# A change to a kernel

A Trainium2 kernel in Tile. Each change is traced through the code before it is run; then its result is given, and at the end why.

## The inputs

From the reference program:

~~~python
D_MODEL = 1024
BATCH = 1
SEQ = 256
DEPTH = 1
N_MEM = 256
EPS = 1e-6
GLA_HEADS = 4
GLA_DK = D_MODEL // 16
GLA_DV = D_MODEL // 8
GLA_RANK = 16
GLA_GATE_NORMALIZER = 16.0
GLA_CHUNK = 64
MOBA_HEADS = 4
MOBA_DH = D_MODEL // 16
MOBA_BLOCK = 256
MOBA_TOPK = 3
MOBA_QBLOCK = 128
MEM_HEADS = 4
MEM_DH = D_MODEL // 16
GLA_QK_W = GLA_HEADS * GLA_DK
GLA_V_W = GLA_HEADS * GLA_DV
MOBA_W = MOBA_HEADS * MOBA_DH
MEM_W = MEM_HEADS * MEM_DH
D_MIX = GLA_V_W + MOBA_W + MEM_W
IN_SPLITS = (GLA_QK_W, GLA_QK_W, GLA_V_W, GLA_V_W, GLA_RANK, MOBA_W, MOBA_W, MOBA_W, MEM_W)
D_IN = sum(IN_SPLITS)
N_GROUPS = 4
EXPERTS_PER_GROUP = 8
N_EXPERTS = N_GROUPS * EXPERTS_PER_GROUP
MOE_TOPK = 2
MOE_FF = D_MODEL // 2
MOE_BLOCK = 128
DEPTH_2 = 2
N_MIXERS = 2
N_ATTN_LAYERS = (DEPTH_2 + 1) // 2
N_SSM_LAYERS = DEPTH_2 // 2
HEAD_DIM = 64
N_HEADS = D_MODEL // (2 * HEAD_DIM)
Q_BLOCK = 128
REL_BUCKETS = 32
REL_MAX_DIST = 128
GROUP_CH = 16
GROUPS = D_MODEL // GROUP_CH
SSM_STATE = 64
def setup_inputs(seed=0):
    out = dict(first_inputs(seed))
    for name, value in second_inputs(seed + 1).items():
        if name != "x":
            out[name + "_2"] = value
    return out
def setup_inputs(seed=0):
    import zlib
    import numpy as np
    out = dict(_drawn_inputs(seed))
    spreads = {}
    factors = {'mem_norm_g': 8.0,
     'gla_out_norm_g': 22.44,
     'moba_q_norm_g': 31.181,
     'moba_k_norm_g': 27.407,
     'mem_q_norm_g': 8.0,
     'mem_k_norm_g': 8.0,
     'b_router_group': 51.615,
     'b_router_expert': 24.718,
     'ssm_lam_re_2': 200.0,
     'ssm_c_re_2': 123.528,
     'ssm_c_im_2': 124.536,
     'ssm_b_glu_2': 64.0,
     'b_gla_gk': 3.259,
     'ffn_norm_g': 7.601,
     'attn_subln_g_2': 43.768,
     'ssm_lam_im_2': 33.328,
     'ssm_log_dt_2': 37.248,
     'ssm_b_re_2': 45.736,
     'ssm_b_im_2': 45.584,
     'norm_g_2': 8.0,
     'attn_lam_2': 8.0,
     'rel_bias_2': 5.897,
     'ple_w_gate_2': 3.753}
    for name, (base, spread) in spreads.items():
        noise = np.random.default_rng([zlib.crc32(name.encode()), seed]).standard_normal(out[name].shape)
        drawn = base * np.exp(spread * noise) if base else spread * noise
        out[name] = jnp.asarray(drawn.astype(out[name].dtype))
    for name, factor in factors.items():
        out[name] = (out[name] * factor).astype(out[name].dtype)
    return out
~~~

## The kernel

This version passes the check below. Parts that the changes do not touch are left out, as marked.

~~~python
import math
from contextlib import nullcontext
import numpy as np
import concourse.bass as bass
from concourse import mybir
F32 = mybir.dt.float32
F32R = mybir.dt.float32r
BF = mybir.dt.bfloat16
I32 = mybir.dt.int32
AF = mybir.ActivationFunctionType
OP = mybir.AluOpType
AX = mybir.AxisListType
P = 128
# ... lines 14 to 36 left out
    same = (q // 64) == (k // 64)
# ... lines 38 to 53 left out
    off, at, parts = {}, 0, []
# ... lines 55 to 61 left out
    off, at, parts = {}, 0, []
# ... lines 63 to 127 left out
    at = []
# ... lines 129 to 175 left out
class Build:
# ... lines 177 to 181 left out
        V = self.nc.vector
# ... lines 183 to 199 left out
        V.scalar_tensor_tensor(t, t, RS_B, t, op0=OP.add, op1=OP.mult)
        V.scalar_tensor_tensor(w, t, RS_C, w, op0=OP.add, op1=OP.mult)
# ... lines 202 to 206 left out
        V.scalar_tensor_tensor(w, t, 1.5, w, op0=OP.add, op1=OP.mult)
        return w
    def squares(self, halves):
        ss = self.sm.tile([P, 2], F32, name="ss2", tag="ss2", bufs=4)
        for h in range(2):
            self.last = self.nc.scalar.activation(self.junk[:, 0:512], halves[h], AF.Square, accum_out=ss[:, h:h + 1])
# ... lines 213 to 234 left out
    def mm3(self, ps, act, ak, w, wk, c0, c1, first, last, pin=lambda i: i):
# ... lines 236 to 240 left out
        pin(nc.tensor.matmul(ps, lo[:, ak, :], whi[:, c0:c1], start=False, stop=last))
# ... lines 242 to 271 left out
    def bcast_row(self, pool, src_row, n, tag, bufs=None, eng=None):
# ... lines 273 to 275 left out
    def pool(self, name, bufs=1, side="left"):
# ... lines 277 to 281 left out
    def run(self):
        nc, tc, a = self.nc, self.tc, self.a
        from contextlib import ExitStack
        with ExitStack() as es:
# ... lines 286 to 296 left out
            with self.pool("prm") as prm:
# ... lines 298 to 307 left out
                with self.pool("mo") as mo:
                    self.mo = mo
# ... lines 310 to 328 left out
    def block1(self):
# ... lines 330 to 374 left out
        nc.scalar.add_instruction(mybir.InstLoadActFuncSet(act_func_set_id=6, name=nc.get_next_instruction_name(), ins=[], outs=[]))
# ... lines 376 to 403 left out
        def evac(pss, scale, tag, bufs, fn=AF.Copy):
# ... lines 405 to 412 left out
        def block(b):
# ... lines 414 to 417 left out
            with self.tc.issue_after(self.his[-3].ins if b < 4 else self.exp.ins):
# ... lines 419 to 478 left out
    def block1_out(self):
# ... lines 480 to 485 left out
        def part(t, hh, w, k, first, last):
            self.mm3(pss[t][hh], act[t], k, w, k % 2, hh * 512, hh * 512 + 512, first, last)
# ... lines 488 to 563 left out
        nc, b1, sm, V = self.nc, self.b1, self.sm, self.nc.vector
# ... lines 565 to 658 left out
        nc, b1, sm, V = self.nc, self.b1, self.sm, self.nc.vector
# ... lines 660 to 687 left out
        nc, b1, sm, V = self.nc, self.b1, self.sm, self.nc.vector
# ... lines 689 to 710 left out
            on = b1.tile([P, 512], F32, name="on", tag="tmp", bufs=3)
# ... lines 712 to 720 left out
    def moe(self):
        nc, mo = self.nc, self.mo
        tc, L, rs, V = self.tc, self.L, self.rs, self.nc.vector
        self.rp["d"] = mo
        self.prefetch(0, RINGS)
        def T(n, shape, dt=F32):
            return mo.tile([P] + shape, dt, name=n)
# ... lines 728 to 765 left out
        def one_hot(gr, ts=(0, 1), o=None):
            o = o or mo.tile([P, 2, 4, CAP], F32, name="OH", tag="OH", bufs=1)
# ... lines 768 to 772 left out
        zero = mo.tile([32, 256], BF, name="zero", tag="slk", bufs=2)
# ... lines 774 to 776 left out
        wz = mo.tile([P, 1024], BF, name="wz", tag="yhi", bufs=2)
# ... lines 778 to 797 left out
        slots, g = T("slots", [2, 32]), T("g", [2, 2])
        def slot_values():
# ... lines 800 to 807 left out
            ss = mo.tile([P, 4, P], F32, name="sl", tag="yhi", bufs=2)
            gs = mo.tile([P, 4, 2, 32], F32, name="gr", tag="yhi", bufs=2)
# ... lines 810 to 821 left out
        xg = mo.tile([P, 8, CAP], F32, name="xg1", tag="ylo", bufs=2)
        for h in range(2):
            gained(xg[:, 4 * h:4 * h + 4, :], pg1[:, 128 * h:128 * h + 128], 4 * h, CAP)
        def gather_steps(oh_of, n, x):
            xg = mo.tile([P, 8, n], F32, name="xg", tag="ylo" if n == CAP else "xg",
                         bufs=2 if n == CAP else 1)
            for half in range(2):
# ... lines 829 to 832 left out
                xt = mo.tile([P, 512], F32, name="xt", tag="yhi", bufs=2)
# ... lines 834 to 843 left out
        def gather(oh_of, n, x):
            xg = mo.tile([P, 8, n], F32, name="xg", tag="ylo" if n == CAP else "xg",
                         bufs=2 if n == CAP else 1)
            xt = []
            for half in range(2):
# ... lines 849 to 852 left out
                xt.append(mo.tile([P, 512], F32, name="xt", tag="yhi", bufs=2))
# ... lines 854 to 863 left out
        def expert(units, xg, s0, ohT, cols, acc, mid=None):
# ... lines 865 to 874 left out
            sg = mo.tile([P, P], F32, name="sg", tag="slk", bufs=2)
# ... lines 876 to 878 left out
            if mid:
                next(mid)
            pt = self.tpt("hidT")
            nc.tensor.transpose(pt[:, 0:P], hid, self.ident)
            hT = mo.tile([P, P], F32, name="hidT", tag="slk", bufs=2)
            V.tensor_copy(hT, pt[:, 0:P])
            oT = ohT()
            ys = []
            for hh in range(2):
                pd = self.mmt("pd")
                u = units(4 + hh).rearrange("p (k c) -> p k c", k=4)
                for j in range(4):
                    nc.tensor.matmul(pd[32 * j:32 * j + 32, :], hT[:, 32 * j:32 * j + 32], u[:, j, :],
                                     start=True, stop=True, skip_group_check=True)
                yhi = mo.tile([P, 512], F32R, name="yhi", tag="yhi", bufs=2)
                ylo = mo.tile([P, 512], F32R, name="ylo", tag="ylo", bufs=2)
                self.hilo(yhi, ylo, pd, gcol)
                ys.append((yhi, ylo))
            def add(hh):
                for t in range(2):
                    o, first, last = acc(t, hh)
                    nc.tensor.matmul(o, oT[:, t * P:(t + 1) * P], ys[hh][0], start=first, stop=False)
                    nc.tensor.matmul(o, oT[:, t * P:(t + 1) * P], ys[hh][1], start=False, stop=last)
                    if first and last:
                        xs = self.x[t][:, hh * 512:(hh + 1) * 512]
                        V.tensor_tensor(xs, xs, o, OP.add)
            if mid:
                next(mid)
            add(0)
            if mid:
                for _ in mid:
                    pass
                self.late = lambda: add(1)
            else:
                add(1)
            return ys[1][1]
        def main_ohT(e):
            po = self.tpt("ohT")
            for t in range(2):
                nc.tensor.matmul(po[:, t * P:(t + 1) * P], posb[:, t, e:e + 1].to_broadcast([P, P]), self.identb,
                                 start=True, stop=True)
            oT = mo.tile([P, 256], F32R, name="oT", tag="oT", bufs=1)
            V.tensor_scalar(oT, po[:, 0:256], self.C("slotp"), None, op0=OP.is_equal)
            return oT
        posb = T("posb", [2, 32], BF)
        V.tensor_copy(posb, pos)
        cmax = T("cmax", [1])
        V.tensor_reduce(cmax, pr[:, 64:96], AX.X, OP.max)
        cnt = T("cnt", [32])
        V.tensor_copy(cnt, pr[:, 64:96])
        cnti = T("cnti", [1], I32)
        V.tensor_copy(cnti, cmax)
        macc = [[self.acc(f"macc{t}{h}") for h in range(2)] for t in range(2)]
        self.late = None
        check = 27
        for e in range(NE):
            if e == NE - 1:
                for p in self.rstack[::-1]:
                    p.__exit__(None, None, None)
                self.hlB = self.pool("hlB", HL, "right")
                self.hl = self.hlB.__enter__()
            s0 = CAP * (e % 4)
            if e < check or e > check + 2:
                self.prefetch(6 * e, RINGS, None, 6 * check + 13 if e < check else 6 * NE)
            def cols():
                if e == 0:
                    slot_values()
                return slots[:, 1, e:e + 1], slots[:, 0, e:e + 1]
            def mid():
                for xg_ in gather_steps(lambda t: OH[:, t].rearrange("p e s -> p (e s)"), P, self.x):
                    xgs.append(xg_)
                    yield
            xgs = []
            y = expert(lambda i: self.units[6 * e + i], xg, s0,
                       lambda: main_ohT(e), cols, lambda t, h, e=e: (macc[t][h], e == 0, e == NE - 1),
                       mid() if e == 0 else None)
            if e == 0:
                xg = xgs[-1]
            elif e % 4 == 3 and e < NE - 1:
                OH = one_hot(e // 4 + 1)
# ... lines 959 to 967 stand in the diff
                done = self.dr.tile([1, 16], F32, name="done")
                with tc.issue_after(nc.sync.dma_start(done, y[0:1, 0:16].bitcast(F32)).ins):
                    self.prefetch(6 * e + 6, RINGS)
        for hh in range(2):
            for t in range(2):
                xs = self.x[t][:, hh * 512:(hh + 1) * 512]
                V.tensor_tensor(xs, xs, macc[t][hh], OP.add)
    def overflow(self, cnt, cmax, pos, oh, g, gather, expert):
        nc, tc, a, mo, V = self.nc, self.tc, self.a, self.mo, self.nc.vector
        nr = 256 // CAP
        flag = mo.tile([P, nr, NE], I32, name="flag", tag="OH", bufs=1)
        for r in range(nr):
            V.tensor_scalar(flag[:, r, :], cnt, float(CAP * r) + 0.5, None, op0=OP.is_gt)
        nrt = mo.tile([P, 1], F32, name="nrt")
        nri = mo.tile([P, 1], I32, name="nri")
        V.memset(nrt, 0.0)
        for r in range(nr):
            V.scalar_tensor_tensor(nrt, cmax, float(CAP * r) + 0.5, nrt, op0=OP.is_gt, op1=OP.add)
        V.tensor_copy(nri, nrt)
        Ga = mo.tile([P, 2, NE + 1], F32, name="Ga")
        for t in range(2):
            V.tensor_scalar(Ga[:, t, 0:NE], oh[0][:, t, :], g[:, 0, t:t + 1], None, op0=OP.mult)
            V.scalar_tensor_tensor(Ga[:, t, 0:NE], oh[1][:, t, :], g[:, 1, t:t + 1], Ga[:, t, 0:NE],
                                   op0=OP.mult, op1=OP.add)
            V.tensor_copy(Ga[:, t, NE:NE + 1], self.rs[t])
        xs = self.dr.tile([P, 2048], F32, name="xsave")
        for t in range(2):
            nc.sync.dma_start(xs[:, t * D:(t + 1) * D], self.x[t])
        ec = mo.tile([P, 1], F32, name="ec")
        rc = mo.tile([P, 1], F32, name="rc")
        V.memset(rc, 0.0)
        flat = flag.rearrange("p r e -> p (r e)")
        rounds = nc.values_load(nri[0:1, 0:1], min_val=0, max_val=nr)
        with tc.For_i(1, rounds, 1) as r:
            V.tensor_scalar(rc, rc, float(CAP), None, op0=OP.add)
            V.memset(ec, -1.0)
            with tc.For_i(0, NE, 1) as e:
                V.tensor_scalar(ec, ec, 1.0, None, op0=OP.add)
                fl = nc.values_load(flat[0:1, bass.ds(r * NE + e, 1)], min_val=0, max_val=1)
                with tc.If(fl > 0):
                    sel = mo.tile([P, NE], F32, name="osel")
                    V.tensor_scalar(sel, self.C("w32"), ec, float(-NE), op0=OP.add, op1=OP.add)
                    V.tensor_scalar(sel, sel, 0.0, None, op0=OP.is_equal)
                    ohr, q = [], mo.tile([P, NE], F32, name="oq")
                    pgs = self.mmt("opgs")
                    po = self.tpt("ooh")
                    for t in range(2):
                        pe = mo.tile([P, 1], F32, name=f"ope{t}")
                        V.tensor_tensor(q, sel, pos[:, t, :], OP.mult)
                        V.tensor_reduce(pe, q, AX.X, OP.add)
                        V.tensor_scalar(pe, pe, rc, -1.0, op0=OP.subtract, op1=OP.add)
                        of = mo.tile([P, P], F32, name="ohf", tag="slk", bufs=2)
                        V.tensor_scalar(of, self.C("slot4"), pe, None, op0=OP.is_equal)
                        nc.tensor.matmul(pgs[:, 0:NE + 1], of, Ga[:, t, :], start=t == 0, stop=t == 1)
                        nc.tensor.transpose(po[:, t * P:(t + 1) * P], of, self.ident)
                        ohr.append(of)
                    gcol = mo.tile([P, 1], F32, name="ogc")
                    rcol = mo.tile([P, 1], F32, name="orc")
                    V.tensor_tensor(q, sel, pgs[:, 0:NE], OP.mult)
                    V.tensor_reduce(gcol, q, AX.X, OP.add)
                    V.tensor_copy(rcol, pgs[:, NE:NE + 1])
                    oT = mo.tile([P, 256], F32R, name="ooT", tag="oT", bufs=1)
                    V.tensor_copy(oT, po[:, 0:256])
                    xo = self.load(xs)
                    xg = gather(lambda t: ohr[t][:, 0:CAP], CAP, [xo[:, t * D:(t + 1) * D] for t in range(2)])
                    units = [self.load(a["moe"][bass.ds(e, 1), i].rearrange("o p c -> (o p) c")) for i in range(6)]
                    expert(units.__getitem__, xg, 0, lambda: oT, lambda: (rcol, gcol),
                           lambda t, hh: ((self.mmt if t else self.tpt)("oacc"), True, True))
    att_v, att_qk = (0, 6), (2, 4, 8, 10)
    def block2(self):
        nc, tc, wk = self.nc, self.tc, self.wk
        o2 = self.off["p2"]
        n2 = max(e for _, e in o2.values())
        prm = wk.tile([P, n2], F32, name="prm2")
        nc.gpsimd.dma_start(prm, self.a["p2"])
        def p2(n):
            s, e = o2[n]
            return prm[:, s:e]
        self.p2 = p2
        with self.pool("s5p") as self.sp:
            self.ffn(0, 0, 0, self.s5_prep())
# ... lines 1049 to 1072 left out
    def add_normed(self, t, halves, grow, half=0, last=False):
        nc, tc = self.nc, self.tc
        with self.tc.issue_after(self.last.ins) if t == 1 else nullcontext():
# ... lines 1076 to 1082 left out
        for h in range(2):
            with tc.issue_after(r_) if h and not last else nullcontext():
                w = gained(1) if h else w0
            xs = self.x[t][:, h * 512:h * 512 + 512]
            r_ = nc.vector.scalar_tensor_tensor(xs, w, r, xs, op0=OP.mult, op1=OP.add).ins
            if last:
                nc.sync.dma_start(self.out[t * P:(t + 1) * P, h * 512:h * 512 + 512], xs)
        if not last:
# ... lines 1091 to 1097 left out
    def ffn(self, f, l, n0, hook=None):
        nc, wk, a = self.nc, self.wk, self.a
        if f == 0:
            act, rs = [], []
            for t in range(2):
                act.append(self.to_T(self.x[t], self.gains(l, n0)))
                with self.tc.issue_after(self.hi.ins):
# ... lines 1105 to 1149 left out
        with self.tc.issue_after(self.act.ins):
# ... lines 1151 to 1174 left out
        V = nc.vector
# ... lines 1176 to 1302 left out
    def ple_proj(self, l, tiles, ps, pin=lambda i: i):
# ... lines 1304 to 1343 left out
        V = self.nc.vector
# ... lines 1345 to 1348 left out
        V.tensor_scalar(n, r, 1.4426950408889634, 12582912.0, op0=OP.mult, op1=OP.add)
# ... lines 1350 to 1353 left out
        V.tensor_scalar(q, r, co[8], co[7], op0=OP.mult, op1=OP.add)
# ... lines 1355 to 1358 left out
        V.tensor_scalar(r.bitcast(I32), n, 8388608.0, None, op0=OP.mult)
# ... lines 1360 to 1362 left out
        V = nc.vector
# ... lines 1364 to 1398 left out
        def cmul(dr, di, xr, xi, yr, yi, u, w, V=V):
# ... lines 1400 to 1431 left out
        V.tensor_scalar(WI, WI, sgn, None, op0=OP.mult)
# ... lines 1433 to 1476 left out
        V = nc.vector
# ... lines 1478 to 1545 left out
    def s5(self):
        nc, tc, a, wk = self.nc, self.tc, self.a, self.wk
        V = nc.vector
        with tc.tile_pool(name="ssm", bufs=1) as sp:
# ... lines 1550 to 1639 left out
            def out(q, lhs, m, last):
                for k in range(4):
                    for j in range(4):
                        i = 4 * k + j
                        pin(nc.tensor.matmul(po[q][32 * j:32 * j + 32, k * P:(k + 1) * P], lhs(k, j),
                                             m[k // 2][:, i % 8 * P:(i % 8 + 1) * P], start=False, stop=last,
# ... lines 1646 to 1743 left out
            def some(ks, passes, first=False, last=False):
                for t in range(2):
                    todo = [(k, p) for k in ks for p in passes]
                    for k, (x, y) in todo:
                        pin(nc.tensor.matmul(ps0[t], act[t][x][:, k, :], w0[k][y], start=first and (k, (x, y)) == todo[0],
                                             stop=last and (k, (x, y)) == todo[-1]))
# ... lines 1750 to 1754 left out
            some((1, 3, 5, 7), with_hi + with_lo, last=True)
# ... lines 1756 to 1807 left out
~~~

## The check

Each version is built for the chip and then run in the instruction-level simulator with its race detector on. The run must end, and the outputs must be finite and agree with the reference within bounds. A version can fail by a data race, a semaphore race, a deadlock, NaN or inf, wrong values, a read of memory that it has not written, or a refusal by the build. The simulator fills memory that was never written with NaN and refuses most reads of bytes that still belong to an earlier tile. Tile gives a tile its slot at its first write; tiles of one tag take their slots in the order in which the code first writes them, while other ready work may be reordered; a deadlock over slots is found when the kernel is built.

## Change 1, to the kernel above

~~~diff
--- before.py
+++ after.py
@@ -959,9 +959,10 @@
                 xg = gather(lambda t: OH[:, t].rearrange("p e s -> p (e s)"), P, self.x)
             if e == check:
                 rv = nc.values_load(cnti[0:1, 0:1], min_val=0, max_val=256)
+                mark = mo.tile([P, 1], F32, name="mark")
                 with tc.If(rv > CAP):
                     self.overflow(cnt, cmax, pos, oh, g, gather, expert)
-                mark = mo.tile([P, 1], F32, name="mark")
+                    nc.gpsimd.memset(mark, 0.0)
                 with tc.issue_after(nc.gpsimd.tensor_copy(mark, y[:, 0:1].bitcast(F32)).ins):
                     self.prefetch(6 * e + 6, RINGS, nc.gpsimd, 6 * check + 22)
             if e == check + 2:
~~~

### Trace

1. The diff has one hunk, inside `if e == check:` (e = 27) of the expert loop in `moe`.
- `mark = mo.tile([P, 1], F32, name="mark")` moves from after the `tc.If` block to before it. Pool `mo`, default tag, shape [128, 1] fp32, 4 bytes a partition.
- `nc.gpsimd.memset(mark, 0.0)` is added inside `with tc.If(rv > CAP):`, after `self.overflow(...)`.
- `nc.gpsimd.tensor_copy(mark, y[:, 0:1].bitcast(F32))` and the prefetch behind it are unchanged. No PSUM bank and no hand-written semaphore is touched.

2. Legality of the new operand. `mark` comes from `mo`, the pool that also gives `y` (`ylo`) and `xg`. The unchanged GpSimd copy writes `mark` and reads `y` there, so the pool is SBUF. The Trainium skill, "GPSIMD Engine Reference", lists `memset` among the engine's common operations and bars only PSUM. The output is fp32 over 128 partitions, so dtype and partition range are legal.

3. Trips of the loop. `check = 27`, so the hunk is traced once. For e = 0 to 26 nothing changes, with prefetch limit 6·27 + 13 = 175. At e = 27 the `If` is traced, then the copy, then `self.prefetch(168, RINGS, nc.gpsimd, 184)`. For e = 28 to 31 `mark` is not named in the printed lines. One tile of this name exists, so no rotation of slots over the tag occurs.

4. Is `mark` read before it is written? Its accesses are now the memset (write, conditional) and the copy (write of all 128 × 1 elements, unconditional). The `issue_after` uses the copy's instruction, `.ins`, not the tile's bytes. No printed line reads `mark`. If the branch is skipped, the copy is the first write that executes, and it reads only `y[:, 0:1]`. An unwritten read of `mark` cannot arise on either path.

5. Is `y` still the right tile at the copy? `y` is `ys[1][1]`, tag `ylo`, bufs=2. Inside `overflow`, `gather` takes an `xg` of tag `ylo` (n == CAP) and `expert` takes two more `ylo` tiles. `y` is live across the block, so it holds one slot and the inner tiles turn over the other. The inner `xg` is consumed by the gate and up matmuls before the first inner `ylo`. Inner `ylo` of hh = 0 is released after `add(0)`, whose matmuls need only `ys[0]` and `oT`; TensorE order is by readiness across different tags. The diff adds no tile of this tag and moves no access to `y`, so this count is what it was. The memset has no input and does not extend the life of `y`.

6. Slot of `mark`. The first write in code order is now the memset inside the block, so the slot is given there, while the last access, and with it the release, lies after the block. Can the allocation wait on something? The tag has one tile and its slot is free, so the memset waits on no release and no cycle over slots forms. `mark` is accessed inside the `If` and after it, so the tile belongs to the enclosing scope, as do `y` and `self.x[t]`, which are accessed on both sides of the block. The lines of the builder that handle a first write inside a conditional block are not printed; no refusal is inferred from them.

7. Ordering of the two writes. With rv > CAP both run on GpSimd: memset, then copy, same bytes. The Trainium skill, "GPSIMD Engine Reference", warns that consecutive Pool instructions are no barrier between Q7 cores. Core k writes partitions 16k to 16k + 15 in both instructions, so no core touches another's bytes. Tile also records the write-after-write on `mark`, and the `If` body is scheduled as a discrete unit that cannot interleave with outside instructions, which puts the copy after the block. With rv ≤ CAP the memset does not run; the copy stands outside the unit, and its dependency is on the block as a whole, as for the later `V.tensor_tensor(xs, xs, macc[t][hh], OP.add)` on `self.x`, written inside the block.

8. Neighbours on GpSimd. The memset follows the `For_i` loops of `overflow` and has no dependency on them. It needs no operand, so it waits for no data from the loop. After the block come the copy and the prefetch DMAs, whose edge to the copy is unchanged. No block is removed, so no wait is lost. Space is unchanged.

9. Weighing. No value that reaches the output depends on `mark`, and no certain fault was found. The riskiest new access is the conditional memset as first write of a tile released outside the block; the unconditional `nc.gpsimd.tensor_copy(mark, ...)` closes it. A build refusal or hang from that scope crossing remains possible only through unseen builder code. The version is expected to pass.

Verdict before the run: it passes the check (chance of passing: 77 in 100).

### Result

The version deadlocked.

~~~text
DeadlockException: Deadlock detected!
Tile xg_4315 (needed by I-4193, BassTileConditionalBlock from kernel.py::963) is waiting for a slot of tag 'ylo' of pool 'mo' (bufs=2); only 1 of that tag's slots is held (by ylo_4141), but this control-flow block can't start until as many are free as its body uses.
If the tiles on a line above must be live at the same time, raise bufs= for their tag or give some of them another tag.
  line 1805, in kernel: with _tile.TileContext(nc) as tc:
~~~

## Trying a fix

I-4193 is the block of `tc.If(rv > CAP)`, line 963. Its body takes `ylo` for `xg_4315`, the `xg` of `gather` in `overflow` with n == CAP, and for the `ylo` tiles of `expert`, so it needs both slots (bufs=2) free before it starts. `ylo_4141` holds one: it is `y`, returned as `ys[1][1]`, whose last reader is the GpSimd copy into `mark`. Before the change that copy had no dependency on the block and could be scheduled ahead of it. The added `nc.gpsimd.memset(mark, 0.0)` makes the copy wait for the block through write-after-write, while the block waits for `y`. A repair must order the copy before the block. Tracing it there keeps the hoisted tile and the conditional memset; more buffers would only cover the cycle.

~~~diff
--- before.py
+++ after.py
@@ -961,8 +961,9 @@
                 rv = nc.values_load(cnti[0:1, 0:1], min_val=0, max_val=256)
                 mark = mo.tile([P, 1], F32, name="mark")
+                marked = nc.gpsimd.tensor_copy(mark, y[:, 0:1].bitcast(F32))
                 with tc.If(rv > CAP):
                     self.overflow(cnt, cmax, pos, oh, g, gather, expert)
                     nc.gpsimd.memset(mark, 0.0)
-                with tc.issue_after(nc.gpsimd.tensor_copy(mark, y[:, 0:1].bitcast(F32)).ins):
+                with tc.issue_after(marked.ins):
                     self.prefetch(6 * e + 6, RINGS, nc.gpsimd, 6 * check + 22)
             if e == check + 2:
~~~

The copy now gives `mark` its slot and is the last reader of `y` before the block, so both `ylo` slots can be free when I-4193 starts. The write-after-write edge runs from copy to block, with no way back. The prefetch stays after the `If` and keeps its edge to the copy. No space is added. The remaining risk is the conditional memset as last access of a tile from outside, or a shifted schedule; `self.x` is already written across the same block. Chance of passing: 92 in 100.

The patched version passed the check.

The pass bears out that tracing the copy ahead of the `If` lets `y` be released before the block. It cures the deadlock; the patched version was not run on a chip. "A repair must order the copy before the block" and "more buffers would only cover the cycle" are too strong: enough more slots could also break the cycle, at a cost in space. Given up: the memset now follows the copy.

## Why change 1 failed

The rule comes from the message: a control-flow block starts only when each tag its body takes tiles from has as many free slots as the body uses. A tile whose last reader must follow the block therefore takes a slot away from it. In the passing kernel no printed line of the block touched `mark` or that `y`, so the copy was free to be ordered ahead and release `y`; that order is inferred from the pass.

On a chip. The build stops while the instructions are being ordered, so no program exists and nothing reaches a chip.

The trace in hindsight. Step 5 went wrong: "`y` is live across the block, so it holds one slot and the inner tiles turn over the other" and "The memset has no input and does not extend the life of `y`." It assumed that code position already put the copy after the block, and that the body could run in one slot. That `y` is live across the block is true of the changed version, but the memset makes it so; the conclusion "so this count is what it was" does not follow.

The message disproves the second assumption: one of the two slots is held, and the block still cannot start on the other.

Step 7 found the write-after-write on `mark` that "puts the copy after the block" but never carried it back to the release of `y`. Step 6 closed "no cycle over slots" on the tag of `mark` alone; step 9 took the unconditional copy as the safeguard, although that copy closed the cycle.

To carry over. When a change makes a later outside instruction depend on a control-flow block, for example by an access to the same tile in both with a write in at least one, list the tiles which that instruction uses and which were first written before the block: they must now stay live across it. For each such tag, check that bufs minus the slots held by tiles that the body does not use still covers the slots, at most bufs, that the body uses.
